# A change to a kernel

A Trainium2 kernel in raw Bass. Each change is traced through the code before it is run; then its result is given, and at the end why.

## The inputs

From the reference program:

~~~python
D_MODEL = 1024
BATCH = 1
SEQ = 128
DEPTH = 1
DEC_BATCH = 1
DEC_SEQ = 128
PAST_LEN = 128
GRID_W = 64
N_HEADS = 8
HEAD_K = D_MODEL // N_HEADS
HEAD_V = D_MODEL // N_HEADS
HGRN_K = N_HEADS * HEAD_K
HGRN_V = N_HEADS * HEAD_V
CHUNK = 16
CONV_DIM = D_MODEL // 2
CONV_WIDTH = 31
N_EXPERTS = 64
N_GROUPS = 8
TOPK_GROUPS = 4
TOP_K = 8
EXPERT_FF = 256
SHARED_FF = 256
ROUTED_SCALE = 2.5
N_MOD = 6
EPS = 1e-6
IN_COLS = 3 * HGRN_K + 2 * HGRN_V + 2 * CONV_DIM + 2 * D_MODEL
kernel_name = 'hybrid_hgrn2_conformer_moe_prefix_diffusion'
_drawn_inputs = setup_inputs
def setup_inputs(seed: int = 0) -> dict:
    key = jax.random.key(seed)
    ks = jax.random.split(key, 32)
    def nrm(k, shape, scale):
        return jax.random.normal(k, shape, jnp.float32) * scale
    d = D_MODEL
    return {
        'x_prompt': nrm(ks[0], (BATCH, SEQ, d), 1.0),
        'x_sample': nrm(ks[1], (DEC_BATCH, DEC_SEQ, d), 1.0),
        'state_hgrn': nrm(ks[2], (DEC_BATCH, DEPTH, 2, N_HEADS, HEAD_K, HEAD_V), 0.3),
        'c': nrm(ks[3], (DEC_BATCH, d), 1.0),
        'c_ctx': nrm(ks[4], (d,), 1.0),
        'w_ada': nrm(ks[5], (DEPTH, d, N_MOD * d), 0.5 * d ** -0.5),
        'b_ada': nrm(ks[6], (DEPTH, N_MOD * d), 0.02),
        'norm1_g': 1.0 + nrm(ks[7], (DEPTH, d), 0.02),
        'w_in': nrm(ks[8], (DEPTH, d, IN_COLS), d ** -0.5),
        'hgrn_lb_logits': nrm(ks[9], (DEPTH, 2, HGRN_K), 0.5),
        'hgrn_norm_g': 1.0 + nrm(ks[10], (DEPTH, HGRN_V), 0.02),
        'w_proj_hgrn': nrm(ks[11], (DEPTH, HGRN_V, d), HGRN_V ** -0.5),
        'conv_dw_w': nrm(ks[12], (DEPTH, CONV_WIDTH, CONV_DIM), CONV_WIDTH ** -0.5),
        'conv_dw_b': nrm(ks[13], (DEPTH, CONV_DIM), 0.02),
        'conv_norm_g': 1.0 + nrm(ks[14], (DEPTH, CONV_DIM), 0.02),
        'conv_norm_b': nrm(ks[15], (DEPTH, CONV_DIM), 0.02),
        'w_proj_conv': nrm(ks[16], (DEPTH, CONV_DIM, d), CONV_DIM ** -0.5),
        'w_out': nrm(ks[17], (DEPTH, d, d), d ** -0.5),
        'norm2_g': 1.0 + nrm(ks[18], (DEPTH, d), 0.02),
        'w_router': nrm(ks[19], (DEPTH, d, N_EXPERTS), d ** -0.5),
        'router_bias': nrm(ks[20], (DEPTH, N_EXPERTS), 0.01),
        'w_expert_gate_up': nrm(ks[21], (DEPTH, N_EXPERTS, d, 2 * EXPERT_FF), d ** -0.5),
        'w_expert_down': nrm(ks[22], (DEPTH, N_EXPERTS, EXPERT_FF, d), EXPERT_FF ** -0.5),
        'w_shared_gate_up': nrm(ks[23], (DEPTH, d, 2 * SHARED_FF), d ** -0.5),
        'w_shared_down': nrm(ks[24], (DEPTH, SHARED_FF, d), SHARED_FF ** -0.5),
        'final_norm_g': 1.0 + nrm(ks[25], (d,), 0.02),
    }
def setup_inputs(seed=0):
    import zlib
    import numpy as np
    out = dict(_drawn_inputs(seed))
    spreads = {}
    factors = {'state_hgrn': 8.0,
     'norm1_g': 2.875,
     'hgrn_norm_g': 6.231,
     'conv_dw_b': 19.177,
     'conv_norm_g': 29.614,
     'conv_norm_b': 37.912,
     'final_norm_g': 7.965,
     'norm2_g': 4.464,
     'router_bias': 3.184}
    for name, (base, spread) in spreads.items():
        noise = np.random.default_rng([zlib.crc32(name.encode()), seed]).standard_normal(out[name].shape)
        drawn = base * np.exp(spread * noise) if base else spread * noise
        out[name] = jnp.asarray(drawn.astype(out[name].dtype))
    for name, factor in factors.items():
        out[name] = (out[name] * factor).astype(out[name].dtype)
    return out
~~~

## The kernel

This version passes the check below. Parts that the changes do not touch are left out, as marked.

~~~python
from contextlib import ExitStack
import concourse.bass as bass
from concourse import mybir
from concourse.alu_op_type import AluOpType as ALU
ACT = mybir.ActivationFunctionType
F32 = mybir.dt.float32
F32R = mybir.dt.float32r
I32 = mybir.dt.int32
U32 = mybir.dt.uint32
AX = mybir.AxisListType.X
P = 128
D = 1024
KD = D // P
NS = 2
T = NS * P
H = 8
NE = 64
FF = 256
TOPK = 8
ROUTED_SCALE = 2.5
EPS = 1e-6
CW = 31
CC = 4
PAD = CW // 2
UW = P + 2 * PAD
C = 64
LEVELS = 7
NX = T * TOPK // C
NI = NE + NX
ITERS = NI // 4
MAIN = NE // 4
BIG = 3.0e38
C_ID, C_MASK = 0, P
C_TRI = C_MASK + LEVELS * P
C_TRIE = C_TRI + P
C_IOTA = C_TRIE + NE
C_LT = C_IOTA + C
C_ECOL = C_LT + 64
C_SUM = C_ECOL + 1
C_ALL = C_SUM + NS
R_C, R_BADA, R_G1, R_G2, R_HG, R_LB = 0, 16, 64, 72, 80, 88
R_DWB, R_CNG, R_CNB = 104, 108, 112
R_ALL = 116
Q0, V0, ZF0, ZB0, OG0, U0, GZ0 = 0, 1024, 2048, 3072, 4096, 5120, 6144
M_SH1, M_SC1, M_GT1, M_SH2, M_SC2, M_GT2 = 0, 8, 16, 24, 32, 40
KB = 1024
BASE = 16512
class Own:
    def __init__(self, eng, sem):
        self.eng, self.sem, self.n = eng, sem, 0
    def mark(self, instruction):
        instruction.then_inc(self.sem, 1)
        self.n += 1
        return self.n
    def wait(self, n=None):
        self.eng.wait_ge(self.sem, self.n if n is None else n)
    def step(self, instruction):
        self.mark(instruction)
        self.wait()
def build(nc, A, outs):
    y_prompt, y_sample, new_state = outs
    ctx = ExitStack()
    with ctx:
        def at(name, kb, shape, dt=F32):
            return nc.alloc_sbuf_tensor_at(name, shape, dt, offset=BASE + int(kb * KB))
        def sem(name):
            return ctx.enter_context(nc.semaphore(name))
# ... lines 68 to 70 left out
        att = at("att", 80, [P, 16, P])
        og = at("og", 88, [P, H, T])
        x_t = at("x_t", 96, [P, KD, T])
        h_t = at("h_t", 104, [P, KD, T])
        qk = at("qk", 112, [P, 4, 16 * P])
        xn = at("xn", 128, [P, NS, D])
        fg = at("fg", 144, [P, 2, 16 * P])
        o_t = at("o_t", 144, [P, H, T])
        k_tok = at("k_tok", 152, [P, 16, P])
        x_tok = at("x_tok", 160, [P, NS, D])
        v_tok = at("v_tok", 160, [P, NS, D])
        s0 = at("s0", 168, [P, 16, P])
        upad = at("upad", 176, [P, CC, NS, UW])
        conv = at("conv", 181, [P, CC, T])
        tmp = at("tmp", 185, [P, 2, 512])
        consts = at("consts", 189, [P, C_ALL])
        vec = at("vec", 194.5, [P, P])
        small = at("small", 195, [P, 256])
        ones = at("ones", 196, [P, P])
        dw = at("dw", 196.5, [P, CW, CC])
        rows = at("rows", 197, [P, P])
        rows_dw = at("rows_dw", 198, [P, P])
        s_new = at("s_new", 197, [P, 16, P])
        k_mix = at("k_mix", 197, [P, 16 * P])
        w_r = at("w_r", 181, [P, KD, NE])
        c_pad = at("c_pad", 205, [P, KD, 32])
        b_router = at("b_router", 207, [P, NE])
        mod = at("mod", 207.25, [P, 48, NS])
        w_gu = [at(f"w_gu{i}", 24 * i, [P, KD, 2 * FF]) for i in range(4)]
        w_dn = [at(f"w_dn{i}", 24 * i + 16, [P, 2, D]) for i in range(4)]
        h_hi = at("h_hi", 112, [P, NS, KD, P], F32R)
        h_lo = at("h_lo", 120, [P, NS, KD, P], F32R)
        x1 = at("x1", 128, [P, NS, D])
        g2row = at("g2row", 136, [P, NS, D])
        xg = [at(f"xg{i}", 144 + 4 * i, [P, KD, P]) for i in range(2)]
        sel_p = [at(f"sel_p{i}", 182 + i, [P, NS, P], F32R) for i in range(2)]
        sel_t = [at(f"sel_t{i}", 154 + i, [P, T], F32R) for i in range(2)]
        act_t = at("act_t", 156, [P, 2, P])
        act_r = at("act_r", 157, [P, 2 * P])
        sil = at("sil", 158, [P, 2 * P])
        y_hi = [at(f"y_hi{i}", 160 + 2 * i, [P, 512], F32R) for i in range(2)]
        y_lo = [at(f"y_lo{i}", 164 + 2 * i, [P, 512], F32R) for i in range(2)]
        fin_g = at("fin_g", 168, [P, D])
        pos_i = at("pos_i", 172, [P, NS, NI + 4])
        comb_i = at("comb_i", 173, [P, NS, NI + 4])
        comb_p = [at(f"comb_p{i}", 174 + i / 32, [P, NS, 2]) for i in range(2)]
        w_slot = [at(f"w_slot{i}", 174.125 + i / 32, [P, 1]) for i in range(2)]
        e_row = at("e_row", 174.5, [P, NX + 4], I32)
        act_s = at("act_s", 176, [P, 2, T])
        sil_s = at("sil_s", 178, [P, 2, T])
        w_sg = at("w_sg", 144, [P, KD, 2 * FF])
        w_sd = at("w_sd", 160, [P, 2, D])
        diag2 = at("diag2", 176, [P, T])
        inv2 = at("inv2", 177, [P, T])
        h_full = at("h_full", 96, [P, NS, KD, P])
        fin = at("fin", 96, [P, NS, D])
        fin_sq = at("fin_sq", 112, [P, NS, D])
        rt = at("rt", 197, [P, 2048])
        def pb(name):
            return ctx.enter_context(nc.psum_tensor(name, [P, 512], F32))
        bank = [pb(f"bank{i}") for i in range(8)]
        y_acc = [[bank[4 + 2 * s + h] for h in range(2)] for s in range(NS)]
        ident = consts[:, C_ID:C_ID + P]
        def sm(lo, n):
            return small[:, lo:lo + n]
        csil = sm(0, 16)
        gain1 = sm(16, 16)
        gain2 = sm(32, 16)
        lb = sm(48, 16)
        oml = sm(64, 16)
        csig = sm(80, 16)
        ssq = sm(96, 2)
        rms = sm(98, 2)
        ssq_c = sm(100, 2)
        rms_c = sm(102, 2)
        ssq_o = sm(104, 16)
        rms_o = sm(120, 16)
        mhalf = sm(136, 16)
        ms2 = sm(152, 2)
        rms2 = sm(154, 2)
        ssqf = sm(156, 2)
        rmsf = sm(158, 2)
        nwork = small[0:1, 162:163].bitcast(I32)
        mod_v = mod[:, :, :]
        s_x, s_cst, s_rows, s_s0, s_wr, s_fing = map(sem, ("x_loaded", "consts_loaded", "rows_loaded", "s0_loaded", "router_loaded", "fing_loaded"))
        s_w = [sem(f"ring_loaded{i}") for i in range(4)]
        s_gu = [sem(f"gu_loaded{i}") for i in range(4)]
        s_dn = [sem(f"dn_loaded{i}") for i in range(4)]
        s_init = sem("init_done")
        own_dve, own_act, own_pool = sem("own_dve"), sem("own_act"), sem("own_pool")
        vec_ready, vec_copied = sem("vec_ready"), sem("vec_copied")
        ssq_ready, rms_ready = sem("ssq_ready"), sem("rms_ready")
        s_pad, part_ready, part_copied = sem("pad_zeroed"), sem("ada_partial"), sem("ada_partial_copied")
        c_sig, c_silu = sem("c_sig"), sem("c_silu")
        xt_ready, xt_copied = sem("xt_ready"), sem("xt_copied")
        xn_done = sem("xn_done")
        mod_ready, mod_done = sem("mod_ready"), sem("mod_done")
        proj_ready = sem("proj_ready")
        act_evac, dve_evac = sem("act_evac"), sem("dve_evac")
        u_gated, fk_done, og_sig = sem("u_gated"), sem("fk_done"), sem("og_sig")
        sc_ready, sc_used = sem("scores_ready"), sem("scores_used")
        mix_done = sem("keys_mixed")
        q_done, k_done, tot_done = sem("q_updated"), sem("k_updated"), sem("totals_done")
# ... lines 174 to 185 left out
        hr_lo = sem("h2_lo_done")
        s_sg, s_sd = sem("shared_gate_up_loaded"), sem("shared_down_loaded")
        cnt_ready, nx_done, end_ready, oh_done = map(sem, ("count_ready", "nx_done", "end_ready", "onehot_done"))
        posm_done, pt1_ready, pt1_copied = sem("posm_done"), sem("post_ready"), sem("post_copied")
# ... lines 190 to 193 left out
        t_ready, t_evac = sem("act_t_ready"), sem("act_t_evac")
        dn_ready, hi_ready, y_ready = sem("dn_ready"), sem("y_hi_ready"), sem("y_split_ready")
        loop_done, y_done, x2_done, sqf_done, f_ssq, f_rms, out_done, s_out = map(sem, ("loop_done", "y_done", "x2_done", "x2_squared", "final_ssq", "final_rms", "out_done", "stored"))
        def cols(w, c0):
            return w.rearrange("(k p) c -> p k c", p=P)[:, :, c0:c0 + 512]
# ... lines 199 to 212 left out
        def tile_of(name):
            src = blocks[number[name]][1]
            k, n = src.shape[1], src.shape[2]
            return ring[number[name] % 4][:, 0:k * n].rearrange("p (k c) -> p k c", k=k)
# ... lines 217 to 219 left out
        for name, n, by in ([(f"xt{j}", 1, "act") for j in range(4)] + [(f"h{j}", 1, "dve") for j in range(4)]
                            + [("u1", 2, "act"), ("u2", 2, "act"), ("q0", 2, "act"), ("zf0", 2, "act"), ("zb0", 2, "act"),
                               ("q1", 2, "act"), ("zf1", 2, "act"), ("zb1", 2, "act"), ("v0", 2, "act"), ("v1", 2, "act"),
                               ("og0", 2, "dve"), ("og1", 2, "dve"), ("ga0", 2, "act"), ("ga1", 2, "act"), ("gb0", 2, "act"),
                               ("gb1", 2, "act"), ("pc", 4, "dve"), ("kt", 4, "act"), ("st", 4, "act"), ("ph0", 2, "dve"), ("ph1", 2, "dve"), ("wo0", 2, "dve"), ("wo1", 2, "dve"),
                               ("t1", 4, "act"), ("g2", 4, "act"), ("hr", 4, "act"), ("sg", 1, "act"), ("su", 1, "dve")]):
            for j in range(n):
                if by == "act":
# ... lines 228 to 233 left out
        def fill_bank(name, j=0):
            return bank[fill_no[name, j] % 4]
        def released(eng, name):
            if name[:3] == "ada":
                eng.wait_ge(part_ready, int(name[3:]) + 1)
            else:
                last = {"pc": ("pc", 3)}.get(name, (name, 1))
                eng.wait_ge(proj_ready, fill_no[last] + 1)
        def evacuated(eng, name, j=0):
            eng.wait_ge(fills[fill_no[name, j]][2], fills[fill_no[name, j]][3])
        def filled(eng, name, j=0):
            eng.wait_ge(proj_ready, fill_no[name, j] + 1)
        def query_mix(level, g):
            m = 1 << level
            base = qk[:, 0, g * P:(g + 1) * P]
            dims = [list(base.ap[0]), [2 * m, P // (2 * m)], [16 * P + m, 2]]
            if m > 1:
                dims.append([1, m])
            return bass.AP(base.tensor, base.offset, dims)
        def halves(arr, level):
            m = 1 << level
            return arr.rearrange("p (n h m) -> p n h m", h=2, m=m)
        off = [0]
        def r(n, *shape):
            v = rt[:, off[0]:off[0] + n]
            off[0] += n
            return v
# ... lines 261 to 270 left out
        best = r(16).rearrange("p (s j) -> p s j", s=NS)
        mask = r(NS * NE).rearrange("p (s e) -> p s e", s=NS)
        comb = r(NS * NE).rearrange("p (s e) -> p s e", s=NS)
        wsum = r(2)
        wrec = r(2)
        posm = r(NS * NE).rearrange("p (s e) -> p s e", s=NS)
        nxt = r(4)
        endx = r(2)
        hot = r(NX)
        hot2 = r(NX)
        hotb = r(NX)
        neg = r(P)
        assert off[0] <= 2048
        ecol = consts[:, C_ECOL:C_ECOL + 1]
        iota_x = consts[0:NE, C_IOTA:C_IOTA + NX]
        def loop(eng, pair):
            eng.wait_ge(items_done, 2)
            n = eng.value_load(nwork, min_val=0, max_val=NI)
            with eng.Fori(0, ITERS) as i:
                with eng.If(n > i * 4):
                    for b in range(2):
                        pair(b, i * 2 + b)
        def by_row(x):
            return x.rearrange("(k p) -> k p", p=P)
        loads_small = [(by_row(A["c_ctx"]), rows[R_C:R_C + 8, :]), (by_row(A["c"][0]), rows[R_C + 8:R_C + 16, :]),
                       (by_row(A["b_ada"][0]), rows[R_BADA:R_BADA + 48, :]), (by_row(A["norm1_g"][0]), rows[R_G1:R_G1 + 8, :]),
                       (by_row(A["norm2_g"][0]), rows[R_G2:R_G2 + 8, :]), (by_row(A["hgrn_norm_g"][0]), rows[R_HG:R_HG + 8, :]),
                       (A["hgrn_lb_logits"][0].rearrange("a (k p) -> (a k) p", p=P), rows[R_LB:R_LB + 16, :]),
                       (by_row(A["conv_dw_b"][0]), rows[R_DWB:R_DWB + 4, :]), (by_row(A["conv_norm_g"][0]), rows[R_CNG:R_CNG + 4, :]),
                       (by_row(A["conv_norm_b"][0]), rows[R_CNB:R_CNB + 4, :]),
                       (A["conv_dw_w"][0].rearrange("w (c p) -> (w c) p", p=P), rows_dw[0:CW * CC, :]),
                       (A["router_bias"].broadcast_to([P, NE]), b_router[:, :])]
        block = ctx.enter_context(nc.Block())
        @block.sync
        def _(sp):
            sp.dma_start(consts[:, :], A["consts"]).then_inc(s_cst, 16)
            for x, dst in loads_small[0::2]:
                sp.dma_start(dst, x).then_inc(s_rows, 16)
            for s, name in enumerate(("x_prompt", "x_sample")):
                sp.dma_start(x_tok[:, s, :], A[name][0]).then_inc(s_x, 16)
            for n, (name, src) in enumerate(blocks):
                if n >= 4:
                    released(sp, blocks[n - 4][0])
                sp.dma_start(tile_of(name), src).then_inc(s_w[n % 4], 16)
                if name == "ph1":
                    released(sp, "pc")
                    sp.dma_start(w_r[:, :, :], A["w_router"][0].rearrange("(k p) e -> p k e", p=P)).then_inc(s_wr, 16)
                if name == "v0":
                    sp.dma_start(s0[:, :, :], A["state_hgrn"][0, 0].rearrange("a h k v -> k (a h) v")).then_inc(s_s0, 16)
                if name == "ph1":
                    evacuated(sp, "st", 3)
                    sp.dma_start(w_sd[:, :, :], A["w_shared_down"][0].rearrange("(k p) c -> p k c", p=P)).then_inc(s_sd, 16)
                    sp.dma_start(new_state[0, 0].rearrange("a h k v -> k (a h) v"), s_new[:, :, :]).then_inc(s_state, 16)
                if name == "wo1":
                    released(sp, "ph1")
                    sp.dma_start(w_sg[:, :, :], cols(A["w_shared_gate_up"][0], 0)).then_inc(s_sg, 16)
                    sp.dma_start(fin_g[:, :], A["final_norm_g"].rearrange("(a d) -> a d", a=1).broadcast_to([P, D])).then_inc(s_fing, 16)
            def load(slot, e):
                sp.dma_start(w_gu[slot][:, :, :], gu_src[e]).then_inc(s_gu[slot], 16)
                sp.dma_start(w_dn[slot][:, :, :], dn_src[e]).then_inc(s_dn[slot], 16)
            last = {i: max(n for n in range(len(blocks)) if n % 4 == i) for i in range(4)}
            for slot, over in ((1, (1, 2)), (3, ()), (0, (0, 1)), (2, (3,))):
                for i in over:
                    released(sp, blocks[last[i]][0])
                if slot == 2:
                    released(sp, "wo1")
                if slot == 3:
                    sp.wait_ge(merged, 4)
                load(slot, slot)
            def slots_free(i, b, down):
                if down:
                    sp.wait_ge(dn_ready, i * 4 + (2 * b - 2))
                else:
                    sp.wait_ge(gu_ready, i * 2 + (b - 1))
            with sp.Fori(1, MAIN) as i:
                for b in range(2):
                    slots_free(i, b, False)
                    for slot in (2 * b, 2 * b + 1):
                        sp.dma_start(w_gu[slot][:, :, :], gu_src[i * 4 + slot]).then_inc(s_gu[slot], 16)
                    slots_free(i, b, True)
                    for slot in (2 * b, 2 * b + 1):
                        sp.dma_start(w_dn[slot][:, :, :], dn_src[i * 4 + slot]).then_inc(s_dn[slot], 16)
            sp.wait_ge(items_done, 2)
            n = sp.value_load(nwork, min_val=0, max_val=NI)
            with sp.Fori(MAIN, ITERS) as i:
                with sp.If(n > i * 4):
                    for b in range(2):
                        experts = [sp.value_load(e_row[0:1, bass.ds(i * 4 + (slot - NE), 1)], min_val=0, max_val=NE - 1) for slot in (2 * b, 2 * b + 1)]
                        slots_free(i, b, False)
                        for slot, e in zip((2 * b, 2 * b + 1), experts):
                            sp.dma_start(w_gu[slot][:, :, :], gu_src[bass.ds(e, 1)].rearrange("a p k f -> (a p) k f")).then_inc(s_gu[slot], 16)
                        slots_free(i, b, True)
                        for slot, e in zip((2 * b, 2 * b + 1), experts):
                            sp.dma_start(w_dn[slot][:, :, :], dn_src[bass.ds(e, 1)].rearrange("a p c d -> (a p) c d")).then_inc(s_dn[slot], 16)
            for s, out in enumerate((y_prompt, y_sample)):
                sp.wait_ge(out_done, s + 1)
                sp.dma_start(out[0], fin[:, s, :]).then_inc(s_out, 16)
            sp.wait_ge(s_state, 16)
            sp.wait_ge(s_out, 32)
        @block.gpsimd
        def _(pool):
            own = Own(pool, own_pool)
            def rsqrt(out, in_, n):
                return nc.gpsimd.tensor_tensor(out, in_, mhalf[:, 0:n], ALU.pow)
            nc.gpsimd.memset(c_pad[:, :, :], 0.0).then_inc(s_pad, 1)
            nc.gpsimd.memset(mhalf, -0.5).then_inc(s_init, 1)
            nc.gpsimd.memset(ones[:, :], 1.0).then_inc(s_init, 1)
            nc.gpsimd.memset(upad[:, :, :, :], 0.0).then_inc(s_init, 1)
            pool.wait_ge(s_init, 3)
            pool.wait_ge(ssq_ready, 1)
            rsqrt(rms, ssq, 2).then_inc(rms_ready, 1)
            pool.wait_ge(vec_copied, 3)
            for half in range(2):
                for d in range(2):
                    for j in range(2):
                        evacuated(pool, f"{('zf', 'zb')[d]}{half}", j)
                        for hh in range(2):
                            hd = half * 4 + j * 2 + hh
                            c = slice(hd * T, (hd + 1) * T)
                            i = d * H + hd
                            nc.gpsimd.tensor_scalar(fg[:, d, c], fg[:, d, c], oml[:, i:i + 1], lb[:, i:i + 1],
# ... lines 392 to 426 left out
        def _(act):
# ... lines 428 to 438 left out
            def copy_partial(j):
                act.wait_ge(part_ready, j + 1)
                if j >= 2:
                    act.wait_ge(mod_ready, j - 1)
                nc.scalar.activation(tmp[:, j % 2, :], bank[4 + j % 2][:, :], ACT.Copy).then_inc(part_copied, 1)
            for j in range(4):
                filled(act, f"xt{j}")
                nc.scalar.activation(x_t[:, 2 * j:2 * j + 2, :].rearrange("p k t -> p (k t)"), fill_bank(f"xt{j}")[:, :],
                                     ACT.Copy).then_inc(act_evac, 1)
# ... lines 448 to 451 left out
            for j in range(2):
                filled(act, "u1", j)
                for c in range(2):
                    ins = nc.scalar.activation(upad[:, 2 * j + c, :, PAD:PAD + P],
# ... lines 456 to 459 left out
            for j in range(2):
                filled(act, "u2", j)
                nc.scalar.activation(tmp[:, j, :], fill_bank("u2", j)[:, :], ACT.Sigmoid).then_inc(act_evac, 1)
            act.wait_ge(u_gated, 2)
            copy_partial(ada_after["u2"])
            def heads(arr, half, j):
                h0 = (half * 4 + j * 2) * T
                return arr[:, h0:h0 + 2 * T]
            for half in range(2):
                for j in range(2):
                    filled(act, f"q{half}", j)
                    nc.scalar.activation(heads(qk[:, 1, :], half, j), fill_bank(f"q{half}", j)[:, :], ACT.Copy).then_inc(act_evac, 1)
                copy_partial(ada_after[f"q{half}"])
                for d, z in enumerate(("zf", "zb")):
                    for j in range(2):
                        filled(act, f"{z}{half}", j)
                        src = fill_bank(f"{z}{half}", j)[:, :]
                        nc.scalar.activation(heads(fg[:, d, :], half, j), src, ACT.Sigmoid)
                        nc.scalar.activation(heads(qk[:, 2 + d, :], half, j), src, ACT.Sigmoid, scale=-1.0).then_inc(act_evac, 1)
                    copy_partial(ada_after[f"{z}{half}"])
            def mix_keys(level):
                if level:
                    act.wait_ge(k_done, 2 * level)
                    act.wait_ge(sc_ready, 4 * (level + 1))
                else:
                    act.wait_ge(fk_done, 32)
                dst = halves(k_mix[:, :], level)
                nc.scalar.activation(dst[:, :, 0, :], halves(qk[:, 2, :], level)[:, :, 0, :], ACT.Copy)
                nc.scalar.activation(dst[:, :, 1, :], halves(qk[:, 3, :], level)[:, :, 1, :], ACT.Copy).then_inc(mix_done, 1)
            for half in range(2):
                for s in range(NS):
                    filled(act, f"v{half}", s)
                    nc.scalar.activation(v_tok[:, s, half * 512:(half + 1) * 512], fill_bank(f"v{half}", s)[:, :], ACT.Copy).then_inc(act_evac, 1)
                    if half == 1 and s == 0:
# ... lines 494 to 497 left out
            for half in range(2):
                for j in range(2):
                    n = half * 2 + j
                    filled(act, f"og{half}", j)
                    if n < 2:
                        act.wait_ge(mod_ready, 12)
# ... lines 504 to 508 left out
            for name, dst in (("ga", ga), ("gb", gb)):
                for half in range(2):
                    for j in range(2):
                        filled(act, f"{name}{half}", j)
                        h0 = half * 4 + j * 2
                        nc.scalar.activation(dst[:, h0:h0 + 2, :].rearrange("p h t -> p (h t)"), fill_bank(f"{name}{half}", j)[:, :],
# ... lines 515 to 522 left out
            def o_and_squares(g):
                act.wait_ge(o_ready, g + 1)
                src = bank[4 + g % 2][:, :]
                nc.scalar.activation(o_t[:, 2 * g:2 * g + 2, :].rearrange("p h t -> p (h t)"), src, ACT.Copy)
                if g >= 2:
                    act.wait_ge(ob_ready, g - 1)
                nc.scalar.activation(tmp[:, g % 2, :], src, ACT.Square).then_inc(o_copied, 1)
            def four_heads(name, dst, j):
                filled(act, name, j)
                nc.scalar.activation(dst[:, 4 * j:4 * j + 4, :].rearrange("p a b -> p (a b)"), fill_bank(name, j)[:, :], ACT.Copy).then_inc(act_evac, 1)
            act.wait_ge(tot_done, LEVELS)
# ... lines 534 to 551 left out
            for name, dst in (("t1", x1), ("g2", g2row)):
# ... lines 553 to 555 left out
                for s in range(NS):
                    for hf in range(2):
                        filled(act, name, 2 * s + hf)
                        nc.scalar.activation(dst[:, s, hf * 512:(hf + 1) * 512], fill_bank(name, 2 * s + hf)[:, :], ACT.Copy).then_inc(act_evac, 1)
            act.wait_ge(lg_ready, 1)
            act.wait_ge(s_state, 16)
            nc.scalar.activation(rt[:, 0:NS * NE], bank[4][:, 0:NS * NE], ACT.Sigmoid).then_inc(lg_sig, 1)
            for j in range(4):
                filled(act, "hr", j)
                s, hf = j // 2, j % 2
                src = fill_bank("hr", j)[:, :].rearrange("t (p k) -> t p k", k=KD)
                ps = slice(64 * hf, 64 * hf + 64)
                nc.scalar.activation(h_hi[:, s, :, ps].rearrange("t k p -> t p k"), src, ACT.Copy)
                nc.scalar.activation(h_full[:, s, :, ps].rearrange("t k p -> t p k"), src, ACT.Copy).then_inc(act_evac, 1)
            filled(act, "sg", 0)
            nc.scalar.activation(sil_s[:, :, :].rearrange("p c t -> p (c t)"), fill_bank("sg")[:, :], ACT.Silu).then_inc(act_evac, 1)
            act.wait_ge(ga_ready, 1)
            nc.scalar.activation(xg[0][:, 0:4, :].rearrange("p k n -> p (k n)"), bank[0][:, :], ACT.Copy).then_inc(ga_evac, 1)
            def pair(b, p):
                act.wait_ge(ga_ready, p + 2)
                nc.scalar.activation(xg[1 - b][:, 0:4, :].rearrange("p k n -> p (k n)"), bank[0][:, :], ACT.Copy).then_inc(ga_evac, 1)
                act.wait_ge(gu_ready, p + 1)
                nc.scalar.activation(sil[:, :], bank[2 + b][:, 0:FF], ACT.Silu).then_inc(sil_ready, 1)
                act.wait_ge(t_ready, p + 1)
                nc.scalar.activation(act_t[:, :, :].rearrange("p c n -> p (c n)"), bank[2 + b][:, 0:2 * P], ACT.Copy).then_inc(t_evac, 1)
                for h in range(2):
                    act.wait_ge(dn_ready, p * 2 + (h + 1))
                    nc.scalar.activation(y_hi[h][:, :], bank[(3 - b, 2 + b)[h]][:, :], ACT.Copy).then_inc(hi_ready, 1)
            loop(act, pair)
            for s in range(NS):
                act.wait_ge(x2_done, s + 1)
                nc.scalar.activation(fin_sq[:, s, :], fin[:, s, :], ACT.Square, accum_out=ssqf[:, s:s + 1]).then_inc(sqf_done, 1)
        @block.vector
        def _(dve):
            own = Own(dve, own_dve)
            V = nc.vector
# ... lines 592 to 608 left out
            def modulation(j0, j1, ready):
                dve.wait_ge(mod_ready, ready)
                for s in range(NS):
                    last = V.tensor_tensor(mod_v[:, j0:j1, s], bank[7][:, 256 + 2 * j0:256 + 2 * j1].rearrange("p (j s) -> p j s", s=NS)[:, :, s],
                                           vec[:, R_BADA + j0:R_BADA + j1], ALU.add)
                    last.then_inc(mod_done, 1)
                dve.wait_ge(mod_done, 2 if j0 == 0 else 4)
            def gains(dst, scale, gain):
                g = dst.rearrange("p (k s) -> p k s", s=NS)
                for s in range(NS):
                    own.step(V.scalar_tensor_tensor(g[:, :, s], mod_v[:, scale:scale + 8, s], 1.0, vec[:, gain:gain + 8], ALU.add, ALU.mult))
            modulation(0, 16, 4)
            gains(gain1, M_SC1, R_G1)
            for j in range(4):
                filled(dve, f"h{j}")
                for kk in range(2):
                    for s in range(NS):
# ... lines 626 to 655 left out
            def score_tiles(level):
                for g in range(4):
                    n = 4 * (level + 1) + g
                    dve.wait_ge(sc_ready, n + 1)
                    src = bank[4 + n % 2][:, :].rearrange("p (a t) -> p a t", a=4)
                    dst = att[:, 4 * g:4 * g + 4, :]
                    if level < 0:
                        V.tensor_tensor(dst, src, ident.unsqueeze(1).broadcast_to([P, 4, P]), ALU.mult).then_inc(sc_used, 1)
                    else:
                        V.copy_predicated(dst, mask_of[level].bitcast(U32), src).then_inc(sc_used, 1)
# ... lines 666 to 673 left out
            def og_gate(half):
                for j in range(2):
                    n = half * 2 + j
                    dve.wait_ge(og_sig, n + 1)
                    for hh in range(2):
                        hd = half * 4 + j * 2 + hh
                        ins = V.scalar_tensor_tensor(og[:, hd, :], fill_bank(f"og{half}", j)[:, hh * T:(hh + 1) * T], vec[:, R_HG + hd:R_HG + hd + 1],
                                                     tmp[:, n % 2, hh * T:(hh + 1) * T], ALU.mult, ALU.mult)
                    ins.then_inc(dve_evac, 1)
# ... lines 683 to 722 left out
            def branch(key, arr, j):
                filled(dve, *key)
                dd = arr[:, 2 * j:2 * j + 2, :].rearrange("p h t -> p (h t)")
                V.tensor_tensor(dd, dd, fill_bank(*key)[:, :], ALU.mult).then_inc(dve_evac, 1)
# ... lines 727 to 729 left out
            def normed(g):
                dve.wait_ge(ob_ready, g + 1)
                oo = o_t[:, 2 * g:2 * g + 2, :].rearrange("p h t -> p (h t)")
                own.step(V.tensor_tensor(oo, oo, bank[6][:, :], ALU.mult))
                V.tensor_tensor(oo, oo, og[:, 2 * g:2 * g + 2, :].rearrange("p h t -> p (h t)"), ALU.mult).then_inc(ob_used, 1)
# ... lines 735 to 750 left out
            for j in range(4):
                key = (f"wo{j // 2}", j % 2)
                filled(dve, *key)
                for kk in range(2):
                    for s in range(NS):
# ... lines 756 to 779 left out
            def one_hots(b, p2):
                for s in range(NS):
                    V.tensor_tensor(sel_p[b][:, s, :].rearrange("t (e j) -> t e j", e=2), iota2,
                                    pos_i[:, s, bass.ds(p2, 2)].unsqueeze(2).broadcast_to([P, 2, C]), ALU.is_equal)
                ins = V.tensor_copy(comb_p[b][:, :, :], comb_i[:, :, bass.ds(p2, 2)])
                ins.then_inc(built, 1)
# ... lines 786 to 843 left out
            one_hots(0, 0)
            filled(dve, "su")
            evacuated(dve, "sg")
            V.tensor_tensor(act_s[:, :, :].rearrange("p c t -> p (c t)"), sil_s[:, :, :].rearrange("p c t -> p (c t)"), fill_bank("su")[:, :], ALU.mult).then_inc(dve_evac, 1)
            dve.wait_ge(pt1_ready, 1)
            V.tensor_copy(tmp[0:NE, 0, :], bank[6][0:NE, :]).then_inc(pt1_copied, 1)
# ... lines 850 to 855 left out
            def transposed(b, p1):
                dve.wait_ge(pt_ready, p1)
                V.tensor_copy(sel_t[b][:, :], bank[0][:, 0:T])
                V.tensor_copy(w_slot[b][0:C, :], bank[0][0:C, T:T + 1])
                V.tensor_copy(w_slot[b][C:P, :], bank[0][C:P, T + 1:T + 2]).then_inc(pt_evac, 1)
            def right_half(b, p1):
                dve.wait_ge(gbk_ready, p1)
                V.tensor_copy(xg[b][:, 4:8, :].rearrange("p k n -> p (k n)"), bank[1][:, :]).then_inc(gbk_evac, 1)
            one_hots(1, 2)
            right_half(0, 1)
            transposed(0, 1)
            def pair(b, p):
                right_half(1 - b, p + 2)
                dve.wait_ge(sil_ready, p + 1)
                dve.wait_ge(pt_evac, p + 1)
                V.scalar_tensor_tensor(act_r[:, :], bank[2 + b][:, FF:2 * FF], w_slot[b][:, 0:1], sil[:, :], ALU.mult, ALU.mult).then_inc(act_ready, 1)
                transposed(1 - b, p + 2)
                one_hots(b, p * 2 + 4)
                for h in range(2):
                    dve.wait_ge(hi_ready, p * 2 + (h + 1))
                    V.tensor_tensor(y_lo[h][:, :], bank[(3 - b, 2 + b)[h]][:, :], y_hi[h][:, :].bitcast(F32), ALU.subtract).then_inc(y_ready, 1)
            loop(dve, pair)
            V.memset(small[:, 179:180], 0.0).then_inc(loop_done, 1)
            dve.wait_ge(s_fing, 16)
# ... lines 880 to 892 left out
        def _(pe):
            mm = nc.tensor.matmul
            def arrived(name):
                n = number[name]
                pe.wait_ge(s_w[n % 4], 16 * (n // 4 + 1))
            def open_fill(name, j=0):
                n = fill_no[name, j]
                if n >= 4:
                    pe.wait_ge(fills[n - 4][2], fills[n - 4][3])
                return bank[n % 4]
# ... lines 903 to 907 left out
            def to_channels(name, src, j):
                b = open_fill(*name)
                for kk in range(2):
                    for s in range(NS):
                        k = 2 * j + kk
                        ins = nc.tensor.transpose(b[:, kk * T + s * P:kk * T + (s + 1) * P], src[:, s, k * P:(k + 1) * P], ident)
                return ins
            for j in range(4):
                to_channels((f"xt{j}", 0), x_tok, j).then_inc(proj_ready, 1)
            def ada_partial(j):
                arrived(f"ada{j}")
                if j >= 2:
                    pe.wait_ge(part_copied, j - 1)
                w = tile_of(f"ada{j}")
                for k in range(KD):
                    g = k % 4
                    ins = mm(bank[4 + j % 2][32 * g:32 * g + 32, :], c_pad[:, k, :], w[:, k, :], start=(k < 4), stop=(k >= 4))
                ins.then_inc(part_ready, 1)
            def ada_sum(j):
                pe.wait_ge(part_copied, j + 1)
                for c in range(4):
                    col = 256 + 2 * (4 * j + c)
                    ins = mm(bank[7][:, col:col + 2], tmp[:, j % 2, c * P:(c + 1) * P], consts[:, C_SUM:C_SUM + NS], start=True, stop=True)
                ins.then_inc(mod_ready, 1)
            def ada(j0, j1):
                for j in range(j0, j1 + 1):
                    if j < j1:
                        ada_partial(j)
                    if j > j0:
                        ada_sum(j - 1)
# ... lines 938 to 1029 left out
            def heads_out(g):
                if g >= 2:
                    pe.wait_ge(o_copied, g - 1)
                for i in range(4):
                    at_ = 4 * g + i
                    h, s = at_ // 2, at_ % 2
                    out = bank[4 + g % 2][:, i * P:(i + 1) * P]
                    ins = mm(out, v_tok[:, s, h * P:(h + 1) * P], att[:, at_, :], start=True, stop=(s == 0))
                    if s:
                        mm(out, s0[:, h, :], qk[:, 1, at_ * P:(at_ + 1) * P], start=False, stop=False)
                        ins = mm(out, s0[:, H + h, :], qk[:, 0, at_ * P:(at_ + 1) * P], start=False, stop=True)
                ins.then_inc(o_ready, 1)
            def squares(g):
                pe.wait_ge(o_copied, g + 1)
                if g == 0:
                    pe.wait_ge(mod_done, 4)
                else:
                    pe.wait_ge(oms_done, g)
                for i in range(4):
                    col = 384 + 4 * g + i
                    ins = mm(bank[7][:, col:col + 1], tmp[:, g % 2, i * P:(i + 1) * P], ones[:, 0:1], start=True, stop=True)
                ins.then_inc(osq_ready, 1)
            def spread(g):
                pe.wait_ge(odiag_done, g + 1)
                if g:
                    pe.wait_ge(ob_used, g)
                mm(bank[6][:, :], ones[:, :], tmp[:, g % 2, :], start=True, stop=True).then_inc(ob_ready, 1)
            def keys_by_token(j):
                b = open_fill("kt", j)
                for i in range(4):
                    d, h = divmod(4 * j + i, H)
                    ins = nc.tensor.transpose(b[:, i * P:(i + 1) * P], qk[:, 2 + d, 2 * h * P:(2 * h + 1) * P], ident)
                ins.then_inc(proj_ready, 1)
            def final_states(j):
                b = open_fill("st", j)
                evacuated(pe, "kt", j)
                for i in range(4):
                    h = (4 * j + i) % H
                    ins = mm(b[:, i * P:(i + 1) * P], k_tok[:, 4 * j + i, :], v_tok[:, 0, h * P:(h + 1) * P], start=True, stop=True)
                ins.then_inc(proj_ready, 1)
# ... lines 1070 to 1094 left out
            def sum_squares(j):
                pe.wait_ge(x1_sq, j + 1)
                if j == 0:
                    pe.wait_ge(o_copied, 4)
                for s in range(NS):
                    for c in range(2):
                        ins = mm(bank[4 + s][:, 0:1], tmp[:, j % 2, c * T + s * P:c * T + (s + 1) * P], ones[:, 0:1], start=(j == 0 and c == 0), stop=(j == 3 and c == 1))
                ins.then_inc(ssq2_ready, 1)
            def to_tokens(name, src, j):
                s, hf = j // 2, j % 2
                b = open_fill(name, j)
                for i in range(4):
                    ins = nc.tensor.transpose(b[:, i * P:(i + 1) * P], src[:, 4 * hf + i, s * P:(s + 1) * P], ident)
                ins.then_inc(proj_ready, 1)
# ... lines 1109 to 1134 left out
            def shared_up(name, c):
                b = open_fill(name) if c == 0 else fill_bank(name)
                col = (0 if name == "sg" else FF) + c * P
                for k in range(KD):
                    ins = mm(b[:, c * T:(c + 1) * T], w_sg[:, k, col:col + P], h_t[:, k, :], start=(k == 0), stop=(k == KD - 1))
                if c:
                    ins.then_inc(proj_ready, 1)
# ... lines 1142 to 1144 left out
            def gather(b, half, p1):
                for i in range(4):
                    k = 4 * half + i
                    for n, (s, part) in enumerate(((0, h_hi), (0, h_lo), (1, h_hi), (1, h_lo))):
                        ins = mm(bank[half][:, i * P:(i + 1) * P], part[:, s, k, :], sel_p[b][:, s, :], start=(n == 0), stop=(n == 3))
                ins.then_inc(gbk_ready if half else ga_ready, 1)
            def turn(b):
                for s in range(NS):
                    nc.tensor.transpose(bank[0][:, s * P:(s + 1) * P], sel_p[b][:, s, :].bitcast(F32), ident)
                for s in range(NS):
                    ins = mm(bank[0][:, T:T + 2], sel_p[b][:, s, :].bitcast(F32), comb_p[b][:, s, :], start=(s == 0), stop=(s == 1))
                ins.then_inc(pt_ready, 1)
            def scatter(b, s, h, last=False):
                for part in (y_hi, y_lo):
                    ins = mm(y_acc[s][h][:, :], sel_t[b][:, s * P:(s + 1) * P], part[h][:, :], start=False, stop=(last and part is y_lo))
                return ins
# ... lines 1161 to 1167 left out
            ins.then_inc(cnt_ready, 1)
            shared_up("su", 0)
            pe.wait_ge(nx_done, 1)
            mm(bank[5][0:NE, 130:131], consts[0:NE, C_TRIE:C_TRIE + NE], nxt[0:NE, 3:4], start=True, stop=True).then_inc(end_ready, 1)
# ... lines 1172 to 1174 left out
            ins.then_inc(pt1_ready, 1)
            shared_up("su", 1)
            pe.wait_ge(built, 1)
            pe.wait_ge(hr_lo, 4)
# ... lines 1179 to 1181 left out
            pe.wait_ge(pt1_copied, 1)
            for s in range(NS):
                out = bank[5][:, 320 + s * NX:320 + (s + 1) * NX]
                mm(out, tmp[0:NE, 0, s * P:(s + 1) * P], hot[0:NE, :], start=True, stop=False)
                mm(out, neg[0:NE, :], hotb[0:NE, :], start=False, stop=True)
                mm(bank[5][:, 384 + s * NX:384 + (s + 1) * NX], tmp[0:NE, 0, T + s * P:T + (s + 1) * P], hot[0:NE, :], start=True, stop=True)
            mm(bank[5][0:1, 256:256 + NX], consts[0:NE, C_ECOL:C_ECOL + 1], hot[0:NE, :], start=True, stop=True)
            mm(bank[5][0:1, 296:297], nxt[0:NE, 3:4], ones[0:NE, 0:1], start=True, stop=True).then_inc(items_ready, 1)
            evacuated(pe, "su")
            gather(0, 1, 1)
            pe.wait_ge(ga_evac, 1)
            turn(0)
            def shared_down():
                pe.wait_ge(items_done, 2)
                pe.wait_ge(s_sd, 16)
                for s in range(NS):
                    for hf in range(2):
                        for c in range(2):
                            mm(y_acc[s][hf][:, :], act_s[:, c, s * P:(s + 1) * P], w_sd[:, c, hf * 512:(hf + 1) * 512], start=(c == 0), stop=False)
            def gather_next(b, p):
                pe.wait_ge(built, p + 2)
                pe.wait_ge(pt_evac, p + 1)
                gather(1 - b, 0, p + 2)
                pe.wait_ge(gbk_evac, p + 1)
                gather(1 - b, 1, p + 2)
            def gate_up(b, p, i):
                pe.wait_ge(ga_evac, p + 1)
                pe.wait_ge(gbk_evac, p + 1)
                for e in range(2):
                    pe.wait_ge(s_gu[2 * b + e], i * 16 + 16)
                for k in range(KD):
                    for e in range(2):
                        ins = mm(bank[2 + b][e * C:(e + 1) * C, :], xg[b][:, k, e * C:(e + 1) * C], w_gu[2 * b + e][:, k, :], start=(k == 0), stop=(k == KD - 1))
                ins.then_inc(gu_ready, 1)
            def down(b, p, i):
                pe.wait_ge(ga_evac, p + 2)
                turn(1 - b)
                pe.wait_ge(act_ready, p + 1)
                for c in range(2):
                    ins = nc.tensor.transpose(bank[2 + b][:, c * P:(c + 1) * P], act_r[:, c * P:(c + 1) * P], ident)
                ins.then_inc(t_ready, 1)
                for e in range(2):
                    pe.wait_ge(s_dn[2 * b + e], i * 16 + 16)
                pe.wait_ge(t_evac, p + 1)
                for out in (bank[3 - b], bank[2 + b]):
                    h = 0 if out is bank[3 - b] else 1
                    for c in range(2):
                        for e in range(2):
                            ins = mm(out[e * C:(e + 1) * C, :], act_t[:, c, e * C:(e + 1) * C], w_dn[2 * b + e][:, c, h * 512:(h + 1) * 512],
                                     start=(c == 0), stop=(c == 1))
                    ins.then_inc(dn_ready, 1)
            def pair(b, p, i):
                gather_next(b, p)
                pe.wait_ge(y_ready, p * 2 - 1)
                gate_up(b, p, i)
                for h in range(2):
                    if h:
                        pe.wait_ge(y_ready, p * 2)
                    for s in range(NS):
                        scatter(1 - b, s, h)
                down(b, p, i)
            evacuated(pe, "hr", 3)
            gate_up(0, 0, 0)
            shared_down()
            gather_next(0, 0)
            down(0, 0, 0)
            pair(1, 1, 0)
            n = pe.value_load(nwork, min_val=0, max_val=NI)
            with pe.Fori(1, ITERS) as i:
                with pe.If(n > i * 4):
                    for b in range(2):
                        pair(b, i * 2 + b, i)
            pe.wait_ge(loop_done, 1)
            for s in range(NS):
                for h in range(2):
                    ins = scatter(1, s, h, last=True)
                ins.then_inc(y_done, 1)
INPUTS = ["x_prompt", "x_sample", "state_hgrn", "c", "c_ctx", "w_ada", "b_ada", "norm1_g", "w_in", "hgrn_lb_logits", "hgrn_norm_g",
          "w_proj_hgrn", "conv_dw_w", "conv_dw_b", "conv_norm_g", "conv_norm_b", "w_proj_conv", "w_out", "norm2_g", "w_router",
          "router_bias", "w_expert_gate_up", "w_expert_down", "w_shared_gate_up", "w_shared_down", "final_norm_g"]
def constants():
    import numpy as np
    n = np.arange(P)
    out = np.zeros((P, C_ALL), np.float32)
    out[:, C_ID:C_ID + P] = n[:, None] == n
    for level in range(LEVELS):
        out[:, C_MASK + P * level:C_MASK + P * (level + 1)] = ((n[:, None] ^ n) >> level) == 1
    out[:, C_TRI:C_TRI + P] = n[:, None] < n
    out[:NE, C_TRIE:C_TRIE + NE] = n[:NE, None] <= n[:NE]
    out[:, C_IOTA:C_IOTA + C] = n[:C]
    out[:, C_LT:C_LT + 64] = (np.arange(8)[:, None] > np.arange(8)).reshape(-1)
    out[:, C_ECOL] = n
    out[:, C_SUM:C_SUM + NS] = (n % 32)[:, None] == np.arange(NS)
    return out
def kernel(**inputs):
    import numpy as np
    import concourse.bacc as bacc
    from concourse.bass_utils import run_bass_kernel_spmd
    nc = bacc.Bacc("TRN2", target_bir_lowering=False, num_devices=1)
    arrays, aps = {}, {}
    for name in INPUTS:
        array = np.ascontiguousarray(inputs[name])
        arrays[f"in_{name}"] = array
        aps[name] = nc.dram_tensor(f"in_{name}", array.shape, mybir.dt.from_np(array.dtype), kind="ExternalInput").ap()
    arrays["in_consts"] = constants()
    aps["consts"] = nc.dram_tensor("in_consts", (P, C_ALL), F32, kind="ExternalInput").ap()
    shapes = [(1, P, D), (1, P, D), (1, 1, 2, H, P, P)]
    outs = [nc.dram_tensor(f"out_{i}", shape, F32, kind="ExternalOutput").ap() for i, shape in enumerate(shapes)]
    build(nc, aps, outs)
    result = run_bass_kernel_spmd(nc, [arrays], core_ids=[0]).results[0]
    return tuple(result[f"out_{i}"] for i in range(len(shapes)))
~~~

## The check

Each version is built for the chip and then run in the instruction-level simulator with its race detector on. The run must end, and the outputs must be finite and agree with the reference within bounds. A version can fail by a data race, a semaphore race, a deadlock, NaN or inf, wrong values, a read of memory that it has not written, or a refusal by the build. The simulator fills memory that was never written with NaN and refuses most reads of bytes that still belong to an earlier tile. The race detector takes semaphore waits and drains, with what follows from them, as order. Queue order serves between TensorE's matmuls and transposes, except in the row-tile case below; on another engine it does not order a compute instruction's write after an earlier compute instruction's read, whatever the distance. It also counts as data races, when nothing orders them, two engines on one PSUM bank and 32-partition quadrant, reads included; two matmuls from different row tiles of one tiling mode into one bank and quadrant; and two Pool instructions in which different Q7 cores both read or both write the same 16 partitions, the cores being counted from each operand's start partition. A wait on an engine's compute instruction covers its earlier compute instructions. Most reads of SBUF or PSUM bytes last written under another tensor's name are refused, padding included.

## Change 1, to the kernel above

~~~diff
--- before.py
+++ after.py
@@ -119,7 +119,7 @@
         act_s = at("act_s", 176, [P, 2, T])
         sil_s = at("sil_s", 178, [P, 2, T])
         w_sg = at("w_sg", 144, [P, KD, 2 * FF])
-        w_sd = at("w_sd", 160, [P, 2, D])
+        w_sd = at("w_sd", 104, [P, 2, D])
         diag2 = at("diag2", 176, [P, T])
         inv2 = at("inv2", 177, [P, T])
         h_full = at("h_full", 96, [P, NS, KD, P])
@@ -319,7 +319,6 @@
                     sp.dma_start(s0[:, :, :], A["state_hgrn"][0, 0].rearrange("a h k v -> k (a h) v")).then_inc(s_s0, 16)
                 if name == "ph1":
                     evacuated(sp, "st", 3)
-                    sp.dma_start(w_sd[:, :, :], A["w_shared_down"][0].rearrange("(k p) c -> p k c", p=P)).then_inc(s_sd, 16)
                     sp.dma_start(new_state[0, 0].rearrange("a h k v -> k (a h) v"), s_new[:, :, :]).then_inc(s_state, 16)
                 if name == "wo1":
                     released(sp, "ph1")
@@ -337,6 +336,8 @@
                 if slot == 3:
                     sp.wait_ge(merged, 4)
                 load(slot, slot)
+            filled(sp, "su")
+            sp.dma_start(w_sd[:, :, :], A["w_shared_down"][0].rearrange("(k p) c -> p k c", p=P)).then_inc(s_sd, 16)
             def slots_free(i, b, down):
                 if down:
                     sp.wait_ge(dn_ready, i * 4 + (2 * b - 2))
@@ -1230,22 +1231,28 @@
                             ins = mm(out[e * C:(e + 1) * C, :], act_t[:, c, e * C:(e + 1) * C], w_dn[2 * b + e][:, c, h * 512:(h + 1) * 512],
                                      start=(c == 0), stop=(c == 1))
                     ins.then_inc(dn_ready, 1)
-            def pair(b, p, i):
-                gather_next(b, p)
-                pe.wait_ge(y_ready, p * 2 - 1)
-                gate_up(b, p, i)
+            def last_results(b, p):
                 for h in range(2):
                     if h:
                         pe.wait_ge(y_ready, p * 2)
                     for s in range(NS):
                         scatter(1 - b, s, h)
+            def pair(b, p, i):
+                gather_next(b, p)
+                pe.wait_ge(y_ready, p * 2 - 1)
+                gate_up(b, p, i)
+                last_results(b, p)
                 down(b, p, i)
             evacuated(pe, "hr", 3)
             gate_up(0, 0, 0)
-            shared_down()
             gather_next(0, 0)
             down(0, 0, 0)
-            pair(1, 1, 0)
+            pe.wait_ge(y_ready, 1)
+            gate_up(1, 1, 0)
+            shared_down()
+            gather_next(1, 1)
+            last_results(1, 1)
+            down(1, 1, 0)
             n = pe.value_load(nwork, min_val=0, max_val=NI)
             with pe.Fori(1, ITERS) as i:
                 with pe.If(n > i * 4):
~~~

### Trace

1. The diff, hunk by hunk.
- Hunk 1: `w_sd` [P, 2, D] fp32, 8192 bytes per partition, moves from 160 KiB to 104 KiB; it now covers 104 to 112.
- Hunk 2: the `w_sd` load (`s_sd` += 16) leaves the `ph1` branch on SP; `evacuated(sp, "st", 3)` stays.
- Hunk 3: the load reappears after the four `load(slot, slot)` calls, behind a new `filled(sp, "su")` on `proj_ready`.
- Hunk 4: the scatters become `last_results`; `shared_down()` (banks 4 to 7, `items_done`, `s_sd`) moves after `gate_up(1, 1, 0)`; `pair(1, 1, 0)` is unrolled with `gather_next(1, 1)` now after `gate_up(1, 1, 0)`. Touched: banks 0 to 3, `xg`, `y_ready`, `ga_evac`, `gbk_evac`.

2. Who else holds 104 to 112 KiB? `h_t` at 104 is [P, 8, 256] fp32, 8192 bytes: the same range. `h_full` at 96 is [P, 2, 8, 128], 8192 bytes, so 96 to 104. `w_dn[3]` sits at 24·3+16 = 88 to 96. `h_hi` starts at 112. `fin` at 96 is [P, 2, 1024], 8192 bytes, 96 to 104. Only `h_t` is overlaid, and no space is added.

3. Is the DMA write ordered after the last read of `h_t`? The printed reader is `shared_up`: `mm(..., h_t[:, k, :], ...)`, with `ins.then_inc(proj_ready, 1)` only at `c == 1`. The fill list gives ("su", 1, "dve") as the last fill, so `filled(sp, "su")` waits for `proj_ready` ≥ `fill_no["su", 0] + 1`, the final count, reached by the last matmul of `shared_up("su", 1)`. A wait on that instruction covers the earlier PE instructions: "sg", "su" c = 0, and whatever PE issues before it. The router and "hr" reads on PE lie in left-out lines; "hr" is numbered before "su" in the fill list, so the count passes through it. Writers of `h_t` for the second norm are left out too; the "su" matmuls consume their output, so they stand before it. After `shared_up("su", 1)` the printed PE code never reads `h_t`. The printed ACT code fills `h_hi` and `h_full` from PSUM. DVE lines 756 to 779 and 786 to 843 are left out and are not guessed at. On the printed lines `filled(sp, "su")` closes this hazard.

4. Who writes `w_sd` under its name before the read? The DMA fills all [P, 2, D]; `shared_down` holds `pe.wait_ge(s_sd, 16)`, and `s_sd` has this single increment. The read is covered.

5. Can the new SP wait form a cycle? `shared_up("su", 1)` comes before `gate_up(0, 0, 0)` and needs `w_sg`, loaded at "wo1", earlier on SP. The four expert loads for trip 0 are issued before the wait. The first later SP wait is i = 1, b = 0: `gu_ready` ≥ 1·2+(0−1) = 1, after the `w_sd` load is issued. PE's `s_sd` wait therefore depends on nothing that PE does later. No cycle arises here.

6. Semaphore values in the new prologue, run by hand.
- `gate_up(0,0,0)`: `ga_evac` ≥ 1, `gbk_evac` ≥ 1; `gu_ready` = 1.
- `gather_next(0,0)`: `built` ≥ 2, `pt_evac` ≥ 1; `ga_ready` = 2, `gbk_ready` = 2. DVE executes `one_hots(1, 2)`, `right_half(0, 1)`, `transposed(0, 1)` before its loop, so these are met.
- `down(0,0,0)`: `ga_evac` ≥ 2, `act_ready` ≥ 1, `t_evac` ≥ 1; `dn_ready` = 2. These come from the ACT and DVE loops, which open with `items_done` ≥ 2, following `items_ready` from earlier PE code.
- `y_ready` ≥ 1, then `gate_up(1,1,0)`: `ga_evac` ≥ 2 from ACT pair 0, `gbk_evac` ≥ 2 from `right_half(1, 2)` at the head of DVE pair 0. Both need only `gather_next(0,0)`. `gu_ready` = 2.
- `gather_next(1,1)`: `built` ≥ 3 from `one_hots(0, 4)` in DVE pair 0, `pt_evac` ≥ 2 from `transposed(1, 2)` in the same pair. It gives `ga_ready` = 3, which releases ACT pair 1; ACT then waits `gu_ready` ≥ 2, already met.
Increment counts per semaphore equal those of the old `pair(1, 1, 0)`, so trips 1 to the last see the same values; the rewritten `pair` emits the same sequence.

7. `value_load(nwork)` on PE and the removed position of `items_done`. The wait in `shared_down` still precedes `pe.value_load(nwork, ...)`. Does `gather_next(0,0)` or `down(0,0,0)`, now ahead of it, need it? They write banks 0 to 3 only, and read `sel_p`, `comb_p` behind `built`. The wait protects banks 4 to 7, and it travels with those writes.

8. Banks 4 to 7. `shared_down` opens each `y_acc[s][hf]` with `start=(c == 0)`, writing a whole bank of 128 × 512. The first scatter, `start=False`, is in `last_results(1, 1)`, which still follows `shared_down`. Full-array matmuls on PE complete in program order, as the Trainium skill page "PSUM — Partial Sum Buffer" states, so the accumulation is opened before it is added to. Earlier readers of banks 4, 5, 6 are still covered by the same or later waits. `act_s` at 176 is read behind `evacuated(pe, "su")`; the loop buffers nearby, `w_slot` at 174.125, `e_row` at 174.5 and `sel_p` at 182 among them, lie outside 176 to 178, so the later read finds it intact.

9. Banks 0 and 1 in the moved `gather_next(1,1)`. Gather half 0 writes bank 0: last readers are ACT's copy (`ga_evac` ≥ 2, waited in `down(0,0,0)`) and `transposed(1, 2)` (`pt_evac` ≥ 2, waited here). Half 1 writes bank 1 behind `gbk_evac` ≥ 2. Both are closed by their own waits.

10. Bank 3 in `gate_up(1,1,0)`. `down(0,0,0)` wrote h = 0 into `bank[3 - 0]`; ACT reads it into `y_hi[0]`, then DVE after `hi_ready` ≥ 1 and increments `y_ready` to 1. The kept `pe.wait_ge(y_ready, 1)` equals the old 1·2−1 and covers both readers.

11. `xg[0]` is rewritten after `gather_next(1,1)` by ACT (`ga_ready` ≥ 3) and DVE (`gbk_ready` ≥ 3); its reader `gate_up(0,0,0)` is an earlier PE instruction, covered by those waits. `xg[1]` is read by `gate_up(1,1,0)` and rewritten only at `ga_ready` ≥ 4. `last_results(1,1)` reads `y_hi[0]`, `y_lo[0]` behind `y_ready` ≥ 1, h = 1 behind `y_ready` ≥ 2, and `sel_t[0]` behind `pt_evac`. `sel_t[0]` is rewritten by `transposed(0, 3)` after `turn(0)` in `down(1,1,0)`, which follows the scatters.

12. The old range 160 to 168 KiB is `y_hi` (160 to 164) and `y_lo` (164 to 168). ACT now writes `y_hi[0]` before `shared_down`, which is why `w_sd` had to leave. Their earlier tenant is `v_tok`, read by PE in `heads_out` and `final_states`, both covered by ACT's `dn_ready` wait; ACT's own `v_tok` writes were consumed by those matmuls. `y_lo` follows through `hi_ready`.

13. Weighing. No printed line shows a fault: counts are unchanged, no cycle forms, and each moved access retains a wait. The riskiest new access is the DMA of `w_sd` over `h_t` at 104 KiB, closed by `filled(sp, "su")`; the residual risk is a data race with a late reader of `h_t` in left-out lines. The forecast is that this version passes.

Verdict before the run: it passes the check (chance of passing: 85 in 100).

### Result

The version passed the check.

## Why change 1 passed

A near version read memory that it had not written, or went out of bounds:

~~~text
RuntimeError: Attempt to read data for sbuf tensor w_sd_119 (id: 76) accessed memory that's potentially conflicting with
  - y_hi0_104 (line 65, 
~~~

From that version to this one:

~~~diff
--- before.py
+++ after.py
@@ -120,5 +120,5 @@
         sil_s = at("sil_s", 178, [P, 2, T])
         w_sg = at("w_sg", 144, [P, KD, 2 * FF])
-        w_sd = at("w_sd", 160, [P, 2, D])
+        w_sd = at("w_sd", 104, [P, 2, D])
         diag2 = at("diag2", 176, [P, T])
         inv2 = at("inv2", 177, [P, T])
@@ -320,5 +320,4 @@
                 if name == "ph1":
                     evacuated(sp, "st", 3)
-                    sp.dma_start(w_sd[:, :, :], A["w_shared_down"][0].rearrange("(k p) c -> p k c", p=P)).then_inc(s_sd, 16)
                     sp.dma_start(new_state[0, 0].rearrange("a h k v -> k (a h) v"), s_new[:, :, :]).then_inc(s_state, 16)
                 if name == "wo1":
@@ -338,4 +337,6 @@
                     sp.wait_ge(merged, 4)
                 load(slot, slot)
+            filled(sp, "su")
+            sp.dma_start(w_sd[:, :, :], A["w_shared_down"][0].rearrange("(k p) c -> p k c", p=P)).then_inc(s_sd, 16)
             def slots_free(i, b, down):
                 if down:
~~~

The reorder puts `shared_down()` after `down(0, 0, 0)` and `pe.wait_ge(y_ready, 1)`. In the kernel before the change it came before `down(0, 0, 0)`, so ACT's `dn_ready` wait kept the `y_hi[h]` writes behind every read of `w_sd`, and both could share 160 KiB.

The near version has the new order with `w_sd` still at 160. `y_hi[0]` is [P, 512] at 4 bytes, 160 to 162 KiB, exactly `w_sd[:, 0, 0:512]`, the first slice that `shared_down` reads. ACT has written it by then. The message names that pair: a read of `w_sd_119` conflicting with `y_hi0_104`. The deciding rule is the check's, shown by the message: most reads of bytes last written under another tensor's name are refused. On a chip that matmul would take `y_hi[0]` data in place of `w_sd` (not run).

`w_sd = at("w_sd", 104, [P, 2, D])` removes the overlap: 8192 bytes, 104 to 112 KiB, the range of `h_t`. A load at "ph1" would fall before `shared_up` reads `h_t` from the same bytes, so it moves behind `filled(sp, "su")`, which waits for the last matmul of `shared_up("su", 1)`, the last printed reader of `h_t`. `pe.wait_ge(s_sd, 16)` then orders the read after the load. The simulator pass settles nothing about the chip.

The trace in hindsight. Step 12 named what the near version's message shows: ACT writes `y_hi[0]` at 160 KiB before `shared_down`. Steps 2 to 4 decided the new place: the overlay on `h_t`, closed by `filled(sp, "su")` and `s_sd`.

Step 2's "Only `h_t` is overlaid" rested on the printed allocations, some being left out. Step 3 rested on the left-out numbering of `fill_no` and the left-out router, "hr" and DVE code. Step 8's cover for earlier readers of banks 4 to 6 rested on the left-out increments of `items_done`. The pass settles, for the simulator's run, the doubt of step 13: no unordered late reader of `h_t` was found.

To carry over. When a matmul block is moved later in a kernel with hand-placed SBUF offsets, compute the byte range of each operand and check whether another tensor on those bytes is now written before the moved read. If the operand is given a new address, its load must be ordered after the earlier reads and writes of the tensor it overlays, on every engine, as by a wait that covers the last of them.
